# A change to a kernel

A Trainium2 kernel in raw Bass. Each change is traced through the code before it is run; then its result is given, and at the end why.

## The inputs

From the reference program:

~~~python
D_MODEL = 1024
BATCH = 1
SEQ = 128
DEPTH = 2
DEC_BATCH = 1
DEC_SEQ = 256
PAST_LEN = 128
GRID_W = 64
N_EVEN = (DEPTH + 1) // 2
N_ODD = DEPTH // 2
EPS = 1e-6
GLA_HEADS = 4
GLA_DK = D_MODEL // 16
GLA_DV = D_MODEL // 8
GLA_RANK = 16
GLA_CHUNK = 64
GLA_GATE_TAU = 16.0
GMLP_GROUPS = 4
GMLP_DIM = D_MODEL // 8
GMLP_CHUNK = 128
ATT_HEADS = 8
ATT_KV_HEADS = 2
HEAD_DIM = D_MODEL // ATT_HEADS
Q_BLOCK = 128
ROPE_THETA = 10000.0
MOE_GROUPS = 4
MOE_PER_GROUP = 8
N_EXPERTS = MOE_GROUPS * MOE_PER_GROUP
MOE_TOPK = 2
D_EXPERT = D_MODEL // 4
GLA_QK_W = GLA_HEADS * GLA_DK
GLA_V_W = GLA_HEADS * GLA_DV
GMLP_W = GMLP_GROUPS * GMLP_DIM
EVEN_SPLITS = (GLA_QK_W, 2 * GLA_QK_W, 2 * GLA_QK_W + GLA_V_W, 2 * GLA_QK_W + 2 * GLA_V_W,
               2 * GLA_QK_W + 2 * GLA_V_W + GLA_RANK, 2 * GLA_QK_W + 2 * GLA_V_W + 2 * GLA_RANK,
               2 * GLA_QK_W + 2 * GLA_V_W + 2 * GLA_RANK + GMLP_W)
EVEN_MIX = GLA_V_W + GMLP_W
ATT_Q_W = ATT_HEADS * HEAD_DIM
~~~

The reference program's inputs, by name, type and shape:

~~~text
x_prompt: float32 [1, 128, 1024]
x_sample: float32 [1, 256, 1024]
state_gla: float32 [1, 1, 2, 4, 64, 128]
cache_k: float32 [1, 1, 128, 2, 128]
cache_v: float32 [1, 1, 128, 2, 128]
c: float32 [1, 1024]
c_ctx: float32 [1024]
w_mod: float32 [2, 1024, 6144]
b_mod: float32 [2, 6144]
norm1_g: float32 [2, 1024]
norm2_g: float32 [2, 1024]
w_in_even: float32 [1, 1024, 2592]
w_gate_up: float32 [1, 2, 16, 256]
b_gate_up: float32 [1, 2, 256]
gla_norm_g: float32 [1, 128]
w_spatial: float32 [1, 4, 128, 128]
b_spatial: float32 [1, 4, 128]
w_out_even: float32 [1, 1024, 1024]
w_in_odd: float32 [1, 1024, 1536]
q_norm_g: float32 [1, 128]
k_norm_g: float32 [1, 128]
w_out_odd: float32 [1, 1024, 1024]
w_router_group: float32 [2, 1024, 4]
b_router_group: float32 [2, 4]
w_router_expert: float32 [2, 1024, 32]
b_router_expert: float32 [2, 32]
w_exp_gate: float32 [2, 32, 1024, 256]
w_exp_up: float32 [2, 32, 1024, 256]
w_exp_down: float32 [2, 32, 256, 1024]
final_norm_g: float32 [1024]
~~~

## The kernel

This version passes the check below. Parts that the changes do not touch are left out, as marked.

~~~python
from contextlib import ExitStack
import numpy as np
import concourse.bass as bass
from concourse import mybir
P = 128
D = 1024
KC = D // P
NB = 3
T = NB * P
EPS = 1e-6
COLS = 512
RING = 6
# ... lines 13 to 20 left out
PAIRS = N_EXP // 2
# ... lines 22 to 76 left out
}
# ... lines 78 to 84 stand in the diff
    for name, chunks in MOD_GROUPS.items():
        if name == group:
            return range(start, start + len(chunks))
        start += len(chunks)
def group_of(i):
    return next(name for name in MOD_GROUPS if i in mods(name))
def weight_chunks():
    def of(group):
        return [("mod", 2 * i + half) for i in mods(group) for half in range(2)]
    first = of("front") + [("even_in", 0), ("even_in", 1)]
    even = iter(of("even"))
# ... lines 96 to 98 left out
        elif step in ("g0", "vg0", "u0"):
            first.append(("even_in", {"g0": 2, "vg0": 3, "u0": 4}[step]))
    first += of("gate") + [("even_out", n) for n in range(2)] + of("norm_1") + of("router") + of("places")
    second = of("norm_2") + [("odd_in", n) for n in range(3)] + of("attention") + [("odd_out", n) for n in range(2)] + of("norm_3")
# ... lines 103 to 109 stand in the diff
def slot_of(j):
# ... lines 111 to 117 left out
def build(nc, d, outs):
    ctx = ExitStack()
    sems = {}
    def S(name):
        if name not in sems:
            sems[name] = ctx.enter_context(nc.semaphore(name))
        return sems[name]
    address = {}
    def sb(name, cols, dt=F32, parts=P):
        address[name] = (nc.sbuf_base + 31) // 32 * 32
        return ctx.enter_context(nc.sbuf_tensor(name, [parts, cols], dt))
    with ctx:
# ... lines 130 to 132 left out
        ht_t = sb("ht", KC * T)
# ... lines 134 to 136 left out
        ident = sb("ident", P)
        before = sb("before", P)
        iota = sb("iota", P)
        masks = sb("masks", len(LEVELS) * P, U8)
        ones = sb("ones", P)
# ... lines 142 to 146 left out
        psum = ctx.enter_context(nc.psum_tensor("psum", [P, 8, 512], F32))
        mod_rows = nc.dram_tensor("mod_rows", (2, 6, 2, D), F32, kind="Internal").ap()
        h_rows = [nc.dram_tensor(f"h_rows_{l}", (T, D), F32, kind="Internal").ap() for l in range(2)]
        X = x_t[:, :].rearrange("p (b n) -> p b n", b=NB)
        H = h_t[:, :].rearrange("p (b n) -> p b n", b=NB)
        HT = ht_t[:, :].rearrange("p (k t) -> p k t", k=KC)
        GS = gs_t[:, :].rearrange("p (a s n) -> p a s n", a=2, s=2)
        GT = gt_t[:, :].rearrange("p (s n) -> p s n", s=2)
        RC = ring[:, :].rearrange("p (r k n) -> p r k n", r=RING, k=KC)
        RG = ring[:, :].rearrange("p (r e k n) -> p r e k n", r=RING, e=2, k=KC)
        RD = ring[:, :].rearrange("p (r e k n) -> p r e k n", r=RING, e=2, k=2)
        RS = ring[:, :].rearrange("p (r e n) -> p r e n", r=RING, e=2)
        def bank(b):
            return psum[:, b, :]
# ... lines 161 to 163 left out
        class View:
            def __init__(self, base):
                self.at, self.base = 0, base
            def __call__(self, cols, pattern=None, parts=P, **sizes):
                v = self.base[0:parts, self.at:self.at + cols]
# ... lines 169 to 175 stand in the diff
        ln_rs, ln_rt, ln_v = sm(12), sm(12), sm(12)
# ... lines 177 to 185 left out
        QK = ve(4 * T, "p (c t) -> p c t", c=4)
        BF = ve(2 * T, "p (c t) -> p c t", c=2)
        BB = ve(2 * T, "p (c t) -> p c t", c=2)
        ATT = ve(12 * P, "p (i t) -> p i t", i=12)
        V = ve(NB * 512, "p (b n) -> p b n", b=NB)
        SG = ve(NB * 512, "p (b n) -> p b n", b=NB)
        VG = ve(NB * 512, "p (b n) -> p b n", b=NB)
# ... lines 193 to 196 left out
        WA = VG[:, 0:1, 0:256].rearrange("p o (k n) -> p (o k) n", k=KC)
# ... lines 198 to 216 left out
        UPD = [QK.rearrange("p c t -> p (c t)")[:, i * 512:(i + 1) * 512] for i in range(2)]
        vo = View(ar)
        QKV = vo(NB * 1536, "p (b n) -> p b n", b=NB)
# ... lines 220 to 226 left out
        ROPE_TMP = [SQ_QK[:, 0:512], SQ_QK[:, 512:1024], PR0[:, 0:512], PR0[:, 512:1024]]
        UPD_O = ROPE_TMP[0:2]
        QT = H[:, :, :].rearrange("p b n -> p (b n)").rearrange("p (h t) -> p h t", h=8)
        vg_ = View(gs_t)
        PR = [PR0.rearrange("p (h n) -> p h n", h=4), vg_(1536, "p (h n) -> p h n", h=4)]
        PT = vg_(1536, "p (k n) -> p k n", k=3)
        OT = HT
        vx = View(ar)
        XT = vx(KC * P, "p (k s) -> p k s", k=KC)
        XS = [vx(D) for _ in range(2)]
# ... lines 237 to 240 left out
        HTS = [vx(256, "p (k s) -> p k s", k=2) for _ in range(2)]
        WR = vx(KC * 36, "p (k n) -> p k n", k=KC)
        BR = vx(40)[0:1, 0:36]
# ... lines 244 to 267 left out
        tab = vx(3 * PLACES, "p (f c) -> p f c", f=3)
# ... lines 269 to 275 stand in the diff
            if name == "mod":
                l, part = MODS[n // 2]
# ... lines 278 to 293 left out
        def used_up(eng, j):
            name, n = CHUNKS[j]
            if name == "mod" and (n < 2 * FRONT or n % 2 == 0):
                eng.wait_ge(S("mod_part_ps"), n + 1)
            elif name == "mod":
                eng.wait_ge(S("rest_stored"), 32 * (n // 2 - FRONT + 1))
# ... lines 300 to 310 stand in the diff
            def load_chunk(j):
# ... lines 312 to 367 left out
        def _(pool):
            def load(dst, src, sem="consts"):
                pool.dma_start(dst, src).then_inc(S(sem), 16)
# ... lines 371 to 378 left out
            load(dest, d["k_dest"])
# ... lines 380 to 387 stand in the diff
                load(b_gate, d["b_gate_up"][0].rearrange("a (c p) -> p (a c)", p=P))
                load(b_spat, d["b_spatial"][0].rearrange("g t -> t g"))
            def store_mod(i, rows, sem):
                l, part = MODS[i]
# ... lines 392 to 398 left out
            for a in range(2):
                for h in range(GLA_HEADS):
                    r = 64 * (h % 2)
                    load(S0[r:r + 64, a, h, :], d["state_gla"][0, 0, a, h], "state_in")
# ... lines 403 to 409 stand in the diff
                load(WGU[a * GLA_RANK:(a + 1) * GLA_RANK, a * QK_W:(a + 1) * QK_W], d["w_gate_up"][0, a], "even_small")
# ... lines 411 to 432 left out
            def experts(l):
                u = 2 * l + 1
                def M(name):
                    return S(f"moe{l}_{name}")
# ... lines 437 to 449 left out
                def gather(q, v, static=False):
# ... lines 451 to 453 left out
                    pool.indirect_dma_start(XS[v], None, h_rows[l], bass.IndirectOffsetOnAxis(ap=from_row[v][:, 0:1].bitcast(U32), axis=0),
                                            bounds_check=T - 1, oob_is_err=False).then_inc(M(f"gathered_{v}"), 16)
                def pair(q, v):
                    pool.wait_ge(M("x_ps"), q * 2 + 2)
# ... lines 458 to 464 stand in the diff
# ... lines 465 to 473 left out
                for v in range(2):
                    pool.wait_ge(M(f"gathered_{v}"), R * 128 + 16)
# ... lines 476 to 482 stand in the diff
            load(GQ, d["q_norm_g"][0].rearrange("(o n) -> o n", o=1).broadcast_to([P, P]), "odd_small")
# ... lines 484 to 494 left out
# ... lines 495 to 501 stand in the diff
        @block.tensor
        def _(pe):
            def chunk(name, n):
# ... lines 505 to 515 stand in the diff
                    pe.wait_ge(S(f"ht_{half}"), NB * TURNS.index(u) + b + 1)
            def project(to, b, w, cols=COLS):
# ... lines 518 to 531 stand in the diff
                    if i >= 2:
                        pe.wait_ge(S("mod_part_sb"), i - 1)
                else:
                    to, sum_bank = MOD_BANKS[group_of(i)]
                    pe.wait_ge(S("mod_part_sb"), i)
                    if (to == sum_bank or scaled(i - 1)) and i > FRONT:
                        pe.wait_ge(S("rest_row_ready"), i - FRONT)
                for half in range(2):
                    w = chunk("mod", 2 * i + half)
                    for r in range(2):
                        for j in range(4):
                            k = 4 * r + j
                            mm = pe.matmul(psum[32 * j:32 * j + 32, to, :], cond_silu[:, k, 2 - 2 * half:34 - 2 * half], w[:, k, :],
                                           start=(half == 0 and r == 0), stop=(half == 1 and r == 1))
                    mm.then_inc(S("mod_part_ps"), 1)
            def mod_sum(i):
                l, part = MODS[i]
                bias = 12 * l + 2 * part
                gain = 24 + 4 * (part // 3) + 2 * l
                pe.wait_ge(S("mod_part_sb"), i + 1)
                if i < FRONT:
                    (to, gain_bank), parts = FRONT_BANKS[i], mod_part[i % 2]
                else:
                    gain_bank, to = MOD_BANKS[group_of(i)]
                    parts = rest_buffers(i)[0]
                    if i > FRONT:
                        pe.wait_ge(S("rest_row_ready"), i - FRONT)
                if scaled(i):
                    pe.matmul(psum[0:4, gain_bank, :], pick_bias[:, 2 * gain:2 * gain + 4], mod_bias[:, :], start=True, stop=True)
                pe.matmul(psum[0:4, to, :], pick[:, 0:4], parts, start=True, stop=False)
                pe.matmul(psum[0:4, to, :], pick_bias[:, 2 * bias:2 * bias + 4], mod_bias[:, :], start=False, stop=True).then_inc(S("mod_sum_ps"), 1)
            def mod_group(group):
                for i in mods(group):
                    mod_products(i)
                    mod_sum(i)
                pe.wait_ge(S("rest_row_ready"), mods(group)[-1] - FRONT + 1)
# ... lines 568 to 585 left out
# ... lines 586 to 592 stand in the diff
                for k in range(KC):
                    mm = pe.matmul(psum[:, c, 0:T], w[:, k, c * P:(c + 1) * P], HT[:, k, :], start=(k == 0), stop=(k == KC - 1))
                mm.then_inc(S("qk_ps"), 1)
            pe.wait_ge(S("even_first"), 16 * 3)
            for k in range(KC):
                mm = pe.matmul(psum[0:32, 4, 0:T], WA[:, k, :], HT[:, k, :], start=(k == 0), stop=(k == KC - 1))
            mm.then_inc(S("decay_in_ps"), 1)
            pe.wait_ge(S("even_first"), 16 * 3)
            pe.wait_ge(S("front_row_ready"), FRONT)
# ... lines 602 to 664 left out
            for b in range(NB):
                for h in range(GLA_HEADS):
# ... lines 667 to 669 left out
                    if b > 0:
# ... lines 671 to 673 left out
                        mm = pe.matmul(to, E2[:, 1, c, (b - 1) * P:b * P], bwd, start=False, stop=True)
                mm.then_inc(S("gla_out"), 1)
            pe.wait_ge(S("vg_normed"), 1)
# ... lines 677 to 703 stand in the diff
                pe.wait_ge(S("chosen"), l + 1)
                pe.matmul(psum[:, 6, 0:4 * 32], before[:, :], oh_sum, start=True, stop=False)
                for a in range(NB):
                    mm = pe.matmul(psum[:, 6, (a + 1) * 32:4 * 32], ones[:, :], oh_sum[:, a:a + 1, :].broadcast_to([P, NB - a, 32]),
# ... lines 708 to 713 left out
                for i in range(6):
                    mm = pe.matmul(psum[:, 7, 0:2 * PLACES], in_slot[:, i, :], in_pair[:, i], start=(i == 0), stop=(i == 5))
                mm.then_inc(S("table_ps"), 1)
# ... lines 717 to 722 stand in the diff
                            t = pe.transpose(psum[:, half, kk * P:(kk + 1) * P], XS[v][:, 4 * half + kk:D:KC], ident[:, :])
                        t.then_inc(M("x_ps"), 1)
                def combine(q, v):
# ... lines 726 to 728 left out
                    for c in range(6):
# ... lines 730 to 735 left out
                        pe.matmul(to, to_token[v][:, b * P:(b + 1) * P], Y_LO[:, cols], start=False, stop=True).then_inc(M("back_ps"), 1)
                def pair(q, v, first=False):
                    for a in range(2):
                        pe.wait_ge(M(f"in_{3 * v + a}"), landed(q, v))
# ... lines 740 to 745 stand in the diff
                                           start=(k == 0), stop=(k == KC - 1))
                    mm.then_inc(M("gate_up"), 1)
# ... lines 748 to 754 left out
                    if not first:
# ... lines 756 to 763 stand in the diff
                        for k in range(2):
                            for e in range(2):
                                mm = pe.matmul(psum[64 * e:64 * e + 64, 4 + n, :], HTS[v][:, k, 64 * e:64 * e + 64],
# ... lines 767 to 773 left out
                R = rounds_of(pe, l)
                with pe.Fori(1, R * (PAIRS // 2)) as i:
                    for v in range(2):
# ... lines 777 to 787 stand in the diff
                if i == 2:
                    pe.wait_ge(S("qkv_ready"), 1)
                if part == 1:
                    pe.wait_ge(S("qkv_ready"), 2 + b)
                cols = slice(256 * part, 256 * part + 256)
                project((4 + i) % 8, b, w[:, :, cols], 256).then_inc(S("odd_in_ps"), 1)
                if i == 2:
                    pe.wait_ge(S("qkv_ready"), 6)
# ... lines 796 to 852 left out
            for i in range(6):
# ... lines 854 to 857 left out
# ... lines 858 to 867 stand in the diff
            act.wait_ge(S("probs_t_used"), i + 1)
# ... lines 869 to 885 stand in the diff
                act.activation(y, v, ACT.Sqrt).then_inc(S("roots"), 1)
            def mod_part_copy(i):
                act.wait_ge(S("mod_part_ps"), 2 * i + 2)
                act.copy(rest_buffers(i)[0], bank(MOD_BANKS[group_of(i)][0])).then_inc(S("mod_part_sb"), 1)
            def mod_row_copy(i):
                part_bank, sum_bank = MOD_BANKS[group_of(i)]
                _, rows, gains = rest_buffers(i)
                act.wait_ge(S("mod_sum_ps"), i + 1)
                if scaled(i):
                    act.copy(gains, psum[0:4, part_bank, :])
                    act.activation(rows, psum[0:4, sum_bank, :], ACT.Identity, bias=1.0).then_inc(S("rest_row_ready"), 1)
                else:
                    act.copy(rows, psum[0:4, sum_bank, :]).then_inc(S("rest_row_ready"), 1)
            def mod_copies(chunks):
# ... lines 900 to 911 stand in the diff
            def spread_copies():
                for c in range(8):
                    part, half, stream = c // 4, c // 2 % 2, c % 2
                    act.wait_ge(S("spread_ps"), c + 1)
                    act.copy(GS[:, part, stream, half * COLS:(half + 1) * COLS], bank(6 + c % 2)).then_inc(S("spread_sb"), 1)
            for i in range(FRONT):
                act.wait_ge(S("mod_part_ps"), 2 * i + 2)
                if i >= 2:
# ... lines 920 to 929 stand in the diff
                act.mul(QK[:, c, :], psum[:, c, 0:T], GLA_DK ** -0.5).then_inc(S("qk_ready"), 1)
            act.wait_ge(S("decay_in_ps"), 1)
            act.copy(AT, psum[0:32, 4, 0:T]).then_inc(S("decay_in_ready"), 1)
# ... lines 933 to 979 left out
# ... lines 980 to 995 stand in the diff
# ... lines 996 to 1019 left out
                R = rounds_of(act, l)
                with act.Fori(1, R * (PAIRS // 2)) as i:
# ... lines 1022 to 1036 stand in the diff
                part, b = divmod(i - 6, 3)
                act.copy(QKV[:, b, D + 256 * part:D + 256 * part + 256], psum[:, (4 + i - 6) % 8, 0:256]).then_inc(S("qkv_ready"), 1)
# ... lines 1039 to 1065 left out
                    att_out(act, i - 2)
# ... lines 1067 to 1073 stand in the diff
            def link(ins):
                links[0] += 1
                ins.then_inc(S("dve_links"), 1)
                dve.wait_ge(S("dve_links"), links[0])
            def inverse_root(tag, v, y, t):
                dve.wait_ge(S("roots"), ROOTS.index(tag) + 1)
                link(dve.reciprocal(y, y))
# ... lines 1081 to 1123 stand in the diff
            dve.tensor_copy(pick_bias[:, :], pick[0:64, 4:4 + 2 * 32])
            dve.tensor_copy(mod_bias[:, :], bias_raw).then_inc(S("bias_ready"), 1)
            dve.wait_ge(S("bias_ready"), 1)
# ... lines 1127 to 1134 stand in the diff
                    link(dve.tensor_copy(front_row[i], gains))
# ... lines 1136 to 1215 left out
            dve.tensor_scalar(ln_v.rearrange("p (i o) -> p i o", o=1), BN[:, :, 7:8], EPS, None, ALU.add).then_inc(S("mean_squares"), 1)
# ... lines 1217 to 1246 left out
            dve.tensor_scalar(gla_ms, gla_ms, 1.0 / GLA_DV, EPS, ALU.mult, ALU.add).then_inc(S("mean_squares"), 1)
# ... lines 1248 to 1253 left out
            for g in range(GROUPS):
                dve.wait_ge(S("spatial_ps"), g + 1)
                cols = slice(g * P, (g + 1) * P)
# ... lines 1257 to 1269 stand in the diff
                link(dve.tensor_copy(LG.rearrange("p b n -> p (b n)"), psum[:, 7, 0:NB * 36]))
# ... lines 1271 to 1337 left out
                found = psum[:, 7, 0:PLACES]
                dve.tensor_copy(tab[:, 2, :], psum[:, 7, PLACES:2 * PLACES])
                link(dve.tensor_scalar(tab_tmp, found, 0.0, NOWHERE, ALU.is_equal, ALU.mult))
# ... lines 1341 to 1358 stand in the diff
# ... lines 1359 to 1394 left out
                R = rounds_of(dve, l)
# ... lines 1396 to 1411 stand in the diff
                dve.wait_ge(S("qkv_ready"), NB * (n + 1))
# ... lines 1413 to 1420 left out
                dve.tensor_scalar(q_ms[n], q_ms[n], 1.0 / HD, EPS, ALU.mult, ALU.add).then_inc(S("mean_squares"), 1)
# ... lines 1422 to 1442 left out
            for i in range(6):
# ... lines 1444 to 1453 left out
# ... lines 1454 to 1462 stand in the diff
# ... lines 1463 to 1476 left out
~~~

## The check

Each version is built for the chip and then run in the instruction-level simulator with its race detector on. The run must end, and the outputs must be finite and agree with the reference within bounds. A version can fail by a data race, a semaphore race, a deadlock, NaN or inf, wrong values, a read of memory that it has not written, or a refusal by the build. The simulator fills memory that was never written with NaN and refuses most reads of bytes that still belong to an earlier tile.

## Change 1, to the kernel above

~~~diff
--- before.py
+++ after.py
@@ -78,7 +78,7 @@
 MODS = [m for group in MOD_GROUPS.values() for m in group]
 FRONT = len(MOD_GROUPS["front"])
 FRONT_BANKS = [(2, 4), (3, 5), (6, 7)]
-MOD_BANKS = {"even": (4, 4), "gate": (7, 7), "norm_1": (4, 5), "router": (4, 5), "places": (4, 5), "norm_2": (2, 3), "attention": (2, 3), "norm_3": (6, 7)}
+MOD_BANKS = {"even": (4, 4), "gate": (7, 7), "norm_1": (0, 1), "router": (2, 3), "places": (2, 3), "norm_2": (2, 3), "attention": (2, 3), "norm_3": (0, 1)}
 EVEN_PLAN = ["part", "g0", "sum", "g1", 0, "g2", 1, "vg0", 2, "vg1", 3, "vg2", 4, "u0", 5, "u1", 6, "u2", 7]
 def mods(group):
     start = 0
@@ -103,7 +103,8 @@
     return first, second
 FIRST, SECOND = weight_chunks()
 CHUNKS = FIRST + SECOND
-ROOTS = ["norm_0", "ln", "gla", "norm_1", "norm_2", "qk_0", "qk_1", "qk_2", "norm_3", "norm_4"]
+ROOTS = (["norm_0_0", "norm_0_1", "norm_0_2", "ln", "gla", "norm_1_0", "norm_1_1", "norm_1_2", "norm_2_0", "norm_2_1", "norm_2_2"]
+         + ["qk_0", "qk_1", "qk_2", "norm_3_0", "norm_3_1", "norm_3_2", "norm_4_0", "norm_4_1", "norm_4_2"])
 TURNS = [0, "cat", 1, 2, 3]
 EVEN_COLS = [0, 2 * QK_W, 2 * QK_W + V_W, 2 * QK_W + 2 * V_W + 2 * GLA_RANK + 512, 2 * QK_W + 2 * V_W + 2 * GLA_RANK]
 A_COL = 2 * QK_W + 2 * V_W
@@ -169,7 +170,7 @@
                 self.at += cols
                 return v.rearrange(pattern, **sizes) if pattern else v
         sm = View(small)
-        ss, ms, rs, rt = sm(3), sm(3), sm(3), sm(3)
+        ss, ms, rs, rt = sm(6), sm(3), sm(3), sm(3)
         b_gate = sm(4)
         b_spat = sm(4)
         gla_ms, gla_rs, gla_rt = sm(12), sm(12), sm(12)
@@ -269,7 +270,7 @@
         from_row = [vx(1) for _ in range(2)]
         token = [vx(2) for _ in range(2)]
         ACC = ht_t[:, :].rearrange("p (b n) -> p b n", b=NB)
-        UPD_M = [XT.rearrange("p k s -> p (k s)"), XS[0]]
+        UPD_M = [XT.rearrange("p k s -> p (k s)")[:, n * 512:(n + 1) * 512] for n in range(2)]
         iota32 = iota[:, 0:32]
         def col_src(j):
             name, n = CHUNKS[j]
@@ -300,11 +301,11 @@
             elif name == "even_in":
                 eng.wait_ge(S(("qk_ps", "v_ps", "g_ps", "vg_ps", "u_ps")[n]), (4, 3, 3, 3, 3)[n])
             elif name == "even_out":
-                eng.wait_ge(S("even_out_ps"), NB * (n + 1))
+                eng.wait_ge(S("even_out_ps"), 2 * NB - 1 + n)
             elif name == "odd_in":
                 eng.wait_ge(S("odd_in_ps"), (3, 6, 12)[n])
             else:
-                eng.wait_ge(S("odd_out_ps"), NB * (n + 1))
+                eng.wait_ge(S("odd_out_ps"), 2 * NB - 1 + n)
         block = ctx.enter_context(nc.Block())
         @block.sync
         def _(sp):
@@ -380,8 +381,8 @@
             load(MASKS_F32, d["k_masks"].rearrange("p l t -> p (l t)"), "even_first")
             def load_router(l):
                 with nc.allow_non_contiguous_dma(reason="router weights"):
-                    load(WR[:, :, 0:4], d["w_router_group"][l].rearrange("(p k) n -> p k n", k=KC), "router_in")
-                    load(WR[:, :, 4:36], d["w_router_expert"][l].rearrange("(p k) n -> p k n", k=KC), "router_in")
+                    load(WR[:, :, 0:4], d["w_router_group"][l].rearrange("(k p) n -> p k n", k=KC), "router_in")
+                    load(WR[:, :, 4:36], d["w_router_expert"][l].rearrange("(k p) n -> p k n", k=KC), "router_in")
                     load(BR[:, 0:4], d["b_router_group"][l].rearrange("(o n) -> o n", o=1), "router_in")
                     load(BR[:, 4:36], d["b_router_expert"][l].rearrange("(o n) -> o n", o=1), "router_in")
             with nc.allow_non_contiguous_dma(reason="small vectors by channel"):
@@ -403,7 +404,7 @@
             for i in range(2, FRONT):
                 pool.wait_ge(S("front_row_ready"), i + 1)
                 store_mod(i, front_row[i], "front_stored")
-            pool.wait_ge(S("h_ready"), NB)
+            pool.wait_ge(S("h_ready"), 2 * NB)
             pool.memset(WGU, 0.0).then_inc(S("pool_steps"), 1)
             pool.wait_ge(S("pool_steps"), 3)
             for a in range(2):
@@ -458,7 +459,7 @@
                     pool.sem_inc(S("pool_waited"), 1)
                     gather(q + 2, v)
                 pool.wait_ge(M("rows_cleared"), 3)
-                pool.wait_ge(S("h_stored"), 16 * (l + 1))
+                pool.wait_ge(S("h_stored"), 16 * NB * (l + 1))
                 pool.wait_ge(S("table_ready"), l + 1)
                 for q in range(2):
                     gather(q, q, static=True)
@@ -476,7 +477,7 @@
                 pool.sem_inc(S("pool_waited"), 1)
             experts(0)
             store_rest("norm_2")
-            pool.wait_ge(S("x_updated"), NB * 2)
+            pool.wait_ge(S("x_updated"), 2 * NB * 2)
             load(CK, d["cache_k"][0, 0].rearrange("t g n -> t (g n)"), "odd_small")
             load(CV, d["cache_v"][0, 0].rearrange("t g n -> t (g n)"), "odd_small")
             load(ROPE, d["k_rope"], "odd_small")
@@ -495,7 +496,7 @@
             experts(1)
             load(GS[:, 0, 0, :], d["final_norm_g"].rearrange("(o n) -> o n", o=1).broadcast_to([P, D]), "rows_in")
             for b in range(NB):
-                pool.wait_ge(S("h_ready"), NB * 4 + b + 1)
+                pool.wait_ge(S("h_ready"), 2 * NB * 4 + b + 1)
                 dst = outs["y_prompt"][0] if b == 0 else outs["y_sample"][0, (b - 1) * P:b * P]
                 pool.dma_start(dst, H[:, b, :]).then_inc(S("stored"), 16)
             pool.wait_ge(S("stored"), 16 * 9)
@@ -505,11 +506,20 @@
                 j = CHUNKS.index((name, n))
                 pe.wait_ge(S(f"chunk_in_{slot_of(j)}"), 16 * fills_of(j))
                 return RC[:, slot_of(j)]
-            def turn(b, ready, count):
+            def turn(b, first_bank, ready, count):
                 pe.wait_ge(S(ready), count)
                 for half in range(2):
                     for kk in range(4):
-                        t = pe.transpose(psum[:, 2 * b + half, kk * P:(kk + 1) * P], H[:, b, 4 * half + kk:D:KC], ident[:, :])
+                        t = pe.transpose(psum[:, first_bank + half, kk * P:(kk + 1) * P], H[:, b, 4 * half + kk:D:KC], ident[:, :])
+                    t.then_inc(S("turned"), 1)
+            def turn_for_router(u, b):
+                if b > 0:
+                    transposed(u, b - 1)
+                for half in range(2):
+                    pe.wait_ge(S("h_ready"), 2 * NB * u + 2 * b + half + 1)
+                    for kk in range(4):
+                        k = 4 * half + kk
+                        t = pe.transpose(psum[:, 4 + half, kk * P:(kk + 1) * P], H[:, b, k * P:(k + 1) * P], ident[:, :])
                     t.then_inc(S("turned"), 1)
             def transposed(u, b=NB - 1):
                 for half in ("top", "low"):
@@ -518,14 +528,10 @@
                 for k in range(KC):
                     mm = pe.matmul(psum[:, to, 0:cols], HT[:, k, b * P:(b + 1) * P], w[:, k, :], start=(k == 0), stop=(k == KC - 1))
                 return mm
-            def turn_and_project(u, ready, counts, w, sem):
-                turn(0, ready, counts[0])
-                turn(1, ready, counts[1])
-                for b in range(NB):
-                    transposed(u, b)
-                    project((6 + b) % 8, b, w).then_inc(S(sem), 1)
-                    if b == 0:
-                        turn(2, ready, counts[2])
+            def project_out(first, last, w, sem):
+                for c in range(first, last):
+                    b, n = divmod(c, 2)
+                    project((6, 7, 0, 1, 2, 3)[c], b, w[n]).then_inc(S(sem), 1)
             def mod_products(i):
                 if i < FRONT:
                     to = i % 2
@@ -586,7 +592,7 @@
             mod_sum(2)
             pe.wait_ge(S("mod_part_sb"), FRONT)
             for b in range(NB):
-                turn(b, "h_ready", b + 1)
+                turn(b, 2 * b, "h_ready", 2 * b + 2)
             transposed(0)
             w = chunk("even_in", 0)
             for c in range(4):
@@ -677,27 +683,34 @@
             for g in range(GROUPS):
                 pe.matmul(psum[:, 3 + g, 0:T], WST[:, g, :], VG[:, :, g * P:(g + 1) * P], start=True, stop=True).then_inc(S("spatial_ps"), 1)
             mod_group("gate")
-            turn_and_project("cat", "cat_ready", (1, 1, 1), chunk("even_out", 0), "even_out_ps")
-            w = chunk("even_out", 1)
             for b in range(NB):
-                project(1 + b, b, w).then_inc(S("even_out_ps"), 1)
+                turn(b, 2 * b, "cat_ready", 1)
+            w = [chunk("even_out", n) for n in range(2)]
+            for b in range(2):
+                transposed("cat", b)
+                project_out(2 * b, 2 * b + 2, w, "even_out_ps")
+            transposed("cat", 2)
+            project_out(4, 5, w, "even_out_ps")
+            turn_for_router(1, 0)
+            project_out(5, 6, w, "even_out_ps")
             def experts(l):
                 u = 2 * l + 1
                 def M(name):
                     return S(f"moe{l}_{name}")
-                mod_group(f"norm_{u}")
-                turn(0, "h_ready", NB * u + 1)
-                turn(1, "h_ready", NB * u + 2)
                 pe.wait_ge(S("router_in"), 16 * 4 * (l + 1))
-                for b in range(NB):
+                def logits(b):
                     transposed(u, b)
                     to = psum[:, 7, b * 36:(b + 1) * 36]
                     for k in range(KC):
                         pe.matmul(to, HT[:, k, b * P:(b + 1) * P], WR[:, k, :], start=(k == 0), stop=False)
-                    mm = pe.matmul(to, ones[0:1, :], BR, start=False, stop=True)
-                    if b == 0:
-                        turn(2, "h_ready", NB * u + 3)
-                mm.then_inc(S("logits_ps"), 1)
+                    return pe.matmul(to, ones[0:1, :], BR, start=False, stop=True)
+                logits(0)
+                turn_for_router(u, 1)
+                mod_products(mods(f"norm_{u}")[0])
+                logits(1)
+                turn_for_router(u, 2)
+                logits(2).then_inc(S("logits_ps"), 1)
+                mod_sum(mods(f"norm_{u}")[0])
                 if l == 0:
                     mod_products(mods("router")[0])
                 pe.wait_ge(M("rows_cleared"), 3)
@@ -717,6 +730,8 @@
                 if l == 0:
                     mod_sum(mods("places")[0])
                 def turn_rows(q, v, first=False):
+                    if first and q == 0:
+                        pe.wait_ge(S("rest_row_ready"), mods(f"norm_{u}")[0] - FRONT + 1)
                     pe.wait_ge(M(f"gathered_{v}"), 16 if first else (q - v) * 8 + 16)
                     for half in range(2):
                         for kk in range(4):
@@ -740,6 +755,8 @@
                     pe.wait_ge(M("x_sb"), q * 2 + 2)
                     if not first:
                         pe.wait_ge(M("hidden"), q)
+                    elif l == 0:
+                        pe.wait_ge(S("rest_row_ready"), mods("places")[0] - FRONT + 1)
                     for k in range(KC):
                         for e in range(2):
                             mm = pe.matmul(psum[64 * e:64 * e + 64, 2, :], XT[:, k, 64 * e:64 * e + 64], RG[:, 3 * v:3 * v + 2, e, k, :],
@@ -756,8 +773,6 @@
                         combine(q - 1, 1 - v)
                     pe.wait_ge(M("hidden_t"), q + 1)
                     pe.wait_ge(M(f"in_{3 * v + 2}"), landed(q, v))
-                    if first and l == 0:
-                        pe.wait_ge(S("rest_row_ready"), mods("places")[0] - FRONT + 1)
                     if not first:
                         pe.wait_ge(M("added"), q * 6 - 2)
                     for n in range(2):
@@ -777,11 +792,23 @@
                         pair(i * 2 + v, v)
                 combine(R * PAIRS - 1, 1)
             experts(0)
-            mod_group("norm_2")
-            turn_and_project(2, "h_ready", [NB * 2 + b + 1 for b in range(NB)], chunk("odd_in", 0), "odd_in_ps")
+            gate, gain = mods("norm_2")
+            mod_products(gate)
+            mod_sum(gate)
+            mod_products(gain)
+            w = chunk("odd_in", 0)
+            for b in range(NB):
+                if b > 0:
+                    transposed(2, b - 1)
+                turn(b, 0, "h_ready", 2 * NB * 2 + 2 * b + 2)
+                transposed(2, b)
+                project(4 + b, b, w).then_inc(S("odd_in_ps"), 1)
+                if b == 0:
+                    mod_sum(gain)
             w = chunk("odd_in", 1)
+            pe.wait_ge(S("rest_row_ready"), gain - FRONT + 1)
             for b in range(NB):
-                project(1 + b, b, w).then_inc(S("odd_in_ps"), 1)
+                project((7, 2, 3)[b], b, w).then_inc(S("odd_in_ps"), 1)
             w = chunk("odd_in", 2)
             for i in range(6):
                 part, b = divmod(i, 3)
@@ -858,10 +885,10 @@
                 turn_probs(i)
             att_values(5)
             pe.wait_ge(S("att_out_ready"), 6)
-            for n in range(2):
-                w = chunk("odd_out", n)
-                for b in range(NB):
-                    project(3 * n + b, b, w).then_inc(S("odd_out_ps"), 1)
+            w = [chunk("odd_out", n) for n in range(2)]
+            project_out(0, 5, w, "odd_out_ps")
+            turn_for_router(3, 0)
+            project_out(5, 6, w, "odd_out_ps")
             experts(1)
         def att_out(act, i):
             b, g = divmod(i, 2)
@@ -869,17 +896,16 @@
             act.copy(OT[:, 4 * g:4 * g + 4, b * P:(b + 1) * P], bank(7).rearrange("p (h t) -> p h t", h=4)).then_inc(S("att_out_ready"), 1)
         @block.scalar
         def _(act):
-            def norm(u):
-                norm_squares(u)
-                inverse_root(f"norm_{u}", ms, rs)
-            def norm_squares(u):
-                if u == 0:
-                    act.wait_ge(S("x_loaded"), 32)
-                for b in range(NB):
-                    if u > 0:
-                        act.wait_ge(S("x_updated"), NB * (u - 1) + b + 1)
-                    a = act.activation(H[:, b, :], X[:, b, :], ACT.Square, accum_out=ss[:, b:b + 1])
+            def norm_block(u, b):
+                for n in range(2):
+                    if u == 0:
+                        act.wait_ge(S("x_loaded"), 32)
+                    else:
+                        act.wait_ge(S("x_updated"), 2 * NB * (u - 1) + 2 * b + n + 1)
+                    cols = slice(n * 512, (n + 1) * 512)
+                    a = act.activation(H[:, b, cols], X[:, b, cols], ACT.Square, scale=D ** -0.5, accum_out=ss[:, 2 * b + n:2 * b + n + 1])
                 a.then_inc(S("squares"), 1)
+                inverse_root(f"norm_{u}_{b}", ms[:, b:b + 1], rs[:, b:b + 1])
             def inverse_root(tag, v, y):
                 n = ROOTS.index(tag) + 1
                 act.wait_ge(S("mean_squares"), n)
@@ -900,12 +926,12 @@
                 for i in chunks:
                     mod_part_copy(i)
                     mod_row_copy(i)
-            def ht_copies(u, both=True):
-                for b in range(NB):
-                    for half in range(2 if both else 1):
-                        act.wait_ge(S("turned"), 6 * TURNS.index(u) + 2 * b + half + 1)
-                        act.copy(HT[:, 4 * half:4 * half + 4, b * P:(b + 1) * P],
-                                 bank(2 * b + half).rearrange("p (k t) -> p k t", k=4)).then_inc(S(("ht_top", "ht_low")[half]), 1)
+            def ht_block(u, b, both=True):
+                first_bank = {0: 2 * b, "cat": 2 * b, 2: 0}.get(u, 4)
+                for half in range(2 if both else 1):
+                    act.wait_ge(S("turned"), 6 * TURNS.index(u) + 2 * b + half + 1)
+                    act.copy(HT[:, 4 * half:4 * half + 4, b * P:(b + 1) * P],
+                             bank(first_bank + half).rearrange("p (k t) -> p k t", k=4)).then_inc(S(("ht_top", "ht_low")[half]), 1)
             act.wait_ge(S("cond_in"), 32)
             act.wait_ge(S("cond_zero"), 1)
             act.activation(cond_silu[:, :, 2:4], cond, ACT.Silu).then_inc(S("cond_ready"), 1)
@@ -920,10 +946,11 @@
                     act.wait_ge(S("mod_sum_ps"), i - 1)
                 act.copy(mod_part[i % 2], bank(i % 2)).then_inc(S("mod_part_sb"), 1)
                 if i == 1:
-                    norm_squares(0)
-                    inverse_root("norm_0", ms, rs)
+                    for b in range(NB):
+                        norm_block(0, b)
                     spread_copies()
-            ht_copies(0)
+            for b in range(NB):
+                ht_block(0, b)
             act.wait_ge(S("front_stored"), 32 * (FRONT - 2))
             for c in range(2):
                 act.wait_ge(S("qk_ps"), c + 1)
@@ -980,16 +1007,26 @@
             act.copy(O.rearrange("p b n -> p (b n)"), psum[:, 0:3, :].rearrange("p b n -> p (b n)")).then_inc(S("o_ready"), 1)
             inverse_root("gla", gla_ms, gla_rs)
             mod_copies(mods("gate"))
-            ht_copies("cat", both=False)
+            for b in range(NB):
+                ht_block("cat", b, both=False)
             def experts(l):
                 u = 2 * l + 1
                 def M(name):
                     return S(f"moe{l}_{name}")
-                norm(u)
-                mod_copies(mods(f"norm_{u}"))
-                ht_copies(u)
-                act.wait_ge(S("h_ready"), NB * (u + 1))
-                act.dma_start(h_rows[l].rearrange("(b p) n -> p b n", p=P), H).then_inc(S("h_stored"), 16)
+                def store_rows(b):
+                    act.wait_ge(S("h_ready"), 2 * NB * u + 2 * b + 2)
+                    act.dma_start(h_rows[l][b * P:(b + 1) * P, :], H[:, b, :]).then_inc(S("h_stored"), 16)
+                norm_block(u, 0)
+                norm_block(u, 1)
+                ht_block(u, 0)
+                store_rows(0)
+                norm_block(u, 2)
+                ht_block(u, 1)
+                store_rows(1)
+                mod_part_copy(mods(f"norm_{u}")[0])
+                ht_block(u, 2, both=False)
+                store_rows(2)
+                mod_row_copy(mods(f"norm_{u}")[0])
                 act.wait_ge(S("router_sub"), l + 1)
                 act.activation(g_tmp, g_tmp, ACT.Exp)
                 act.activation(rival[:, :, 0:1], rival[:, :, 1:2], ACT.Exp).then_inc(S("router_exp"), 1)
@@ -1022,15 +1059,22 @@
                     for v in range(2):
                         pair(i * 2 + v, v)
             experts(0)
-            mod_copies(mods("norm_2")[:1])
-            norm(2)
-            mod_copies(mods("norm_2")[1:])
-            ht_copies(2)
+            gate, gain = mods("norm_2")
+            mod_part_copy(gate)
+            norm_block(2, 0)
+            mod_row_copy(gate)
+            mod_part_copy(gain)
+            ht_block(2, 0)
+            norm_block(2, 1)
+            mod_row_copy(gain)
+            ht_block(2, 1)
+            norm_block(2, 2)
+            ht_block(2, 2)
             for i in range(12):
                 act.wait_ge(S("odd_in_ps"), i + 1)
                 if i < 6:
                     n, b = divmod(i, 3)
-                    act.copy(QKV[:, b, n * 512:(n + 1) * 512], bank((6 + i) % 8)).then_inc(S("qkv_ready"), 1)
+                    act.copy(QKV[:, b, n * 512:(n + 1) * 512], bank((4, 5, 6, 7, 2, 3)[i])).then_inc(S("qkv_ready"), 1)
                     if b == 2:
                         inverse_root(f"qk_{n}", q_ms[n], q_rs[n])
                     continue
@@ -1067,7 +1111,8 @@
             att_out(act, 4)
             att_out(act, 5)
             experts(1)
-            norm(4)
+            for b in range(NB):
+                norm_block(4, b)
         @block.vector
         def _(dve):
             links = [0]
@@ -1081,43 +1126,42 @@
                 link(dve.scalar_tensor_tensor(t, y, -0.5, y, ALU.mult, ALU.mult))
                 link(dve.tensor_tensor(t, t, v, ALU.mult))
                 link(dve.scalar_tensor_tensor(y, t, 1.5, y, ALU.add, ALU.mult))
-            def norm(u):
-                norm_means(u)
-                norm_apply(u)
-            def norm_means(u):
-                dve.wait_ge(S("squares"), u + 1)
-                if u > 0:
-                    dve.wait_ge(S("x_updated"), NB * u)
-                dve.tensor_scalar(ms, ss, 1.0 / D, EPS, ALU.mult, ALU.add).then_inc(S("mean_squares"), 1)
-            def norm_apply(u):
-                inverse_root(f"norm_{u}", ms, rs, rt)
+            def norm_root(u, b):
+                dve.wait_ge(S("squares"), NB * u + b + 1)
+                mean, root = ms[:, b:b + 1], rs[:, b:b + 1]
+                dve.scalar_tensor_tensor(mean, ss[:, 2 * b:2 * b + 1], EPS, ss[:, 2 * b + 1:2 * b + 2], ALU.add, ALU.add).then_inc(S("mean_squares"), 1)
+                inverse_root(f"norm_{u}_{b}", mean, root, rt[:, b:b + 1])
+            def norm_block(u, b):
+                norm_root(u, b)
+                norm_apply(u, b)
+            def norm_apply(u, b):
+                root = rs[:, b:b + 1]
                 if u == 0:
                     dve.wait_ge(S("spread_sb"), 8)
                 else:
                     dve.wait_ge(S("rows_in"), 16 * u)
-                for b in range(NB):
-                    s = min(b, 1)
-                    gain = GS[:, 1, s, :] if u < 4 else GS[:, 0, 0, :]
-                    a = dve.scalar_tensor_tensor(H[:, b, :], X[:, b, :], rs[:, b:b + 1], gain, ALU.mult, ALU.mult)
-                    if u == 4:
-                        a.then_inc(S("h_ready"), 1)
-                        continue
-                    link(a)
-                    dve.tensor_tensor(H[:, b, :], H[:, b, :], GS[:, 0, s, :], ALU.add).then_inc(S("h_ready"), 1)
-            def ht_copies(u):
-                for b in range(NB):
-                    dve.wait_ge(S("turned"), 6 * TURNS.index(u) + 2 * b + 2)
-                    dve.tensor_copy(HT[:, 4:8, b * P:(b + 1) * P], bank(2 * b + 1).rearrange("p (k t) -> p k t", k=4)).then_inc(S("ht_low"), 1)
-            def update(u, ps, bank_of, buf):
+                if u == 4:
+                    dve.scalar_tensor_tensor(H[:, b, :], X[:, b, :], root, GS[:, 0, 0, :], ALU.mult, ALU.mult).then_inc(S("h_ready"), 1)
+                    return
+                s = min(b, 1)
+                for n in range(2):
+                    cols = slice(n * 512, (n + 1) * 512)
+                    link(dve.scalar_tensor_tensor(H[:, b, cols], X[:, b, cols], root, GS[:, 1, s, cols], ALU.mult, ALU.mult))
+                    dve.tensor_tensor(H[:, b, cols], H[:, b, cols], GS[:, 0, s, cols], ALU.add).then_inc(S("h_ready"), 1)
+            def ht_low(u, b, at):
+                dve.wait_ge(S("turned"), 6 * TURNS.index(u) + 2 * b + 2)
+                dve.tensor_copy(HT[:, 4:8, b * P:(b + 1) * P], bank(at).rearrange("p (k t) -> p k t", k=4)).then_inc(S("ht_low"), 1)
+            def update(u, ps, buf):
                 dve.wait_ge(S("gate_in"), 16 * (u + 1))
                 for c in range(6):
-                    n, b = divmod(c, 3)
+                    b, n = divmod(c, 2)
                     cols = slice(n * 512, (n + 1) * 512)
                     dve.wait_ge(S(ps), c + 1)
-                    link(dve.tensor_tensor(buf[c % 2], bank(bank_of(c)), GT[:, min(b, 1), cols], ALU.mult))
-                    a = dve.tensor_tensor(X[:, b, cols], X[:, b, cols], buf[c % 2], ALU.add)
+                    link(dve.tensor_tensor(buf[n], bank((6, 7, 0, 1, 2, 3)[c]), GT[:, min(b, 1), cols], ALU.mult))
+                    dve.tensor_tensor(X[:, b, cols], X[:, b, cols], buf[n], ALU.add).then_inc(S("x_updated"), 1)
                     if n == 1:
-                        a.then_inc(S("x_updated"), 1)
+                        norm_block(u + 1, b)
+                ht_low(u + 1, 2, 5)
             dve.memset(ones[:, :], 1.0)
             dve.memset(cond_silu, 0.0).then_inc(S("cond_zero"), 1)
             dve.wait_ge(S("mod_small"), 16 * 7)
@@ -1127,8 +1171,10 @@
             dve.tensor_tensor(mod_bias[32:64, :], bias_raw[32:64, :], mod_bias[32:64, :], ALU.subtract).then_inc(S("bias_ready"), 1)
             for i in range(FRONT):
                 if i == 2:
-                    norm_means(0)
-                    norm_apply(0)
+                    for b in range(NB):
+                        norm_root(0, b)
+                    for b in range(NB):
+                        norm_apply(0, b)
                 dve.wait_ge(S("mod_sum_ps"), i + 1)
                 sums, gains = (psum[0:4, to, :] for to in FRONT_BANKS[i])
                 if scaled(i):
@@ -1257,13 +1303,13 @@
                 a = dve.scalar_tensor_tensor(H[:, :, 512 + g * P:512 + (g + 1) * P], psum[:, 3 + g, 0:T].rearrange("p (b c) -> p b c", b=NB),
                                              b_spat[:, g:g + 1], U[:, :, cols], ALU.add, ALU.mult)
             a.then_inc(S("cat_ready"), 1)
-            ht_copies("cat")
-            update(0, "even_out_ps", lambda c: (6 + c) % 8, UPD)
+            for b in range(NB):
+                ht_low("cat", b, 2 * b + 1)
+            update(0, "even_out_ps", UPD)
             def experts(l):
                 u = 2 * l + 1
                 def M(name):
                     return S(f"moe{l}_{name}")
-                norm(u)
                 def wide(v, n):
                     return v.rearrange("p (b o) -> p b o", o=1).broadcast_to([P, NB, n])
                 dve.wait_ge(S("logits_ps"), l + 1)
@@ -1341,18 +1387,20 @@
                 link(dve.scalar_tensor_tensor(tab[:, 1, :], found, -1.0, tab_tmp, ALU.add, ALU.add))
                 link(dve.tensor_scalar(tab_tmp, tab[:, 1, :], float(T), float(-T), ALU.is_ge, ALU.mult))
                 dve.tensor_tensor(tab[:, 0, :], tab[:, 1, :], tab_tmp, ALU.add).then_inc(S("table_ready"), 1)
+                def add_half(q, c, first=False):
+                    b, n = divmod(c, 2)
+                    dve.wait_ge(M("back_ps"), q * 6 + c + 1)
+                    acc = ACC[:, b, n * 512:(n + 1) * 512]
+                    found = bank((6, 7, 4, 5, 6, 7)[c])
+                    if first:
+                        dve.tensor_copy(acc, found).then_inc(M("added"), 1)
+                    else:
+                        dve.tensor_tensor(acc, acc, found, ALU.add).then_inc(M("added"), 1)
                 def add_back(q, first=False):
+                    if not first:
+                        dve.wait_ge(M("added"), q * 6)
                     for c in range(6):
-                        b, n = divmod(c, 2)
-                        dve.wait_ge(M("back_ps"), q * 6 + c + 1)
-                        if not first and c == 0:
-                            dve.wait_ge(M("added"), q * 6)
-                        acc = ACC[:, b, n * 512:(n + 1) * 512]
-                        found = bank((6, 7, 4, 5, 6, 7)[c])
-                        if first:
-                            dve.tensor_copy(acc, found).then_inc(M("added"), 1)
-                        else:
-                            dve.tensor_tensor(acc, acc, found, ALU.add).then_inc(M("added"), 1)
+                        add_half(q, c, first)
                 def column(field, q, static):
                     return tab[:, field:field + 1, q:q + 1] if static else tab[:, field:field + 1, bass.ds(q, 1)]
                 def one(v):
@@ -1396,16 +1444,28 @@
                 with dve.Fori(1, R * (PAIRS // 2)) as i:
                     for v in range(2):
                         pair(i * 2 + v, v)
-                add_back(R * PAIRS - 1)
-                dve.wait_ge(M("added"), R * (PAIRS * 6))
+                dve.wait_ge(M("added"), R * (PAIRS * 6) - 6)
                 dve.wait_ge(S("gate_in"), 16 * (u + 1))
                 dve.wait_ge(M("x_sb"), R * (PAIRS * 2) + 2)
-                dve.wait_ge(M("gathered_0"), R * 128 + 16)
-                for b in range(NB):
-                    link(dve.tensor_tensor(UPD_M[b % 2], ACC[:, b, :], GT[:, min(b, 1), :], ALU.mult))
-                    dve.tensor_tensor(X[:, b, :], X[:, b, :], UPD_M[b % 2], ALU.add).then_inc(S("x_updated"), 1)
+                def update_block(b):
+                    dve.wait_ge(M("added"), R * (PAIRS * 6) - 4 + 2 * b)
+                    for n in range(2):
+                        cols = slice(n * 512, (n + 1) * 512)
+                        link(dve.tensor_tensor(UPD_M[n], ACC[:, b, cols], GT[:, min(b, 1), cols], ALU.mult))
+                        dve.tensor_tensor(X[:, b, cols], X[:, b, cols], UPD_M[n], ALU.add).then_inc(S("x_updated"), 1)
+                last = R * PAIRS - 1
+                add_half(last, 0)
+                add_half(last, 1)
+                update_block(0)
+                add_half(last, 2)
+                add_half(last, 3)
+                norm_block(u + 1, 0)
+                add_half(last, 4)
+                add_half(last, 5)
+                for b in (1, 2):
+                    update_block(b)
+                    norm_block(u + 1, b)
             experts(0)
-            norm(2)
             dve.wait_ge(S("odd_small"), 16 * 5)
             for n in range(3):
                 heads_ = KV_HEADS if n == 2 else 4
@@ -1454,9 +1514,8 @@
                 if i >= 1:
                     dve.wait_ge(S("probs_t_used"), i)
                 dve.tensor_copy(PT[:, 0:blocks_, :], psum[:, 4:4 + blocks_, :]).then_inc(S("probs_t_ready"), 1)
-            update(2, "odd_out_ps", lambda c: c, UPD_O)
+            update(2, "odd_out_ps", UPD_O)
             experts(1)
-            norm(4)
 _INS = ["x_prompt", "x_sample", "state_gla", "cache_k", "cache_v", "c", "c_ctx", "w_mod", "b_mod", "norm1_g", "norm2_g",
         "w_in_even", "w_gate_up", "b_gate_up", "gla_norm_g", "w_spatial", "b_spatial", "w_out_even", "w_in_odd", "q_norm_g",
         "k_norm_g", "w_out_odd", "w_router_group", "b_router_group", "w_router_expert", "b_router_expert", "w_exp_gate",
~~~

### Trace

1. Hunks in order.
- MOD_BANKS: norm_1 and norm_3 move to (0,1), router and places to (2,3).
- ROOTS gets one tag per norm and block; `ss` grows from 3 to 6 columns; `UPD_M` becomes two 512-column halves of XT.
- used_up thresholds for even_out and odd_out become 5 and 6.
- Router weights load as `(k p)`. Pool waits follow `h_ready` at 6 per norm, `h_stored` at 48 per layer and `x_updated` at 6 per update.
- PE: `turn` takes a bank; `turn_for_router` (banks 4, 5) and `project_out` (banks 6,7,0,1,2,3) are new; router logits interleave with turns. Norm 2 turns into banks 0 and 1, and odd_in projects into 4,5,6 and then 7,2,3.
- ACT: per-block squares, `ht_block`, per-block row stores, new QKV source banks.
- DVE: per-block means and roots, half-width `h_ready`, update fused with norm, split final add-back.

2. Root arithmetic. ACT squares with `scale=D ** -0.5`, so each half accumulates sum(x²)/1024. DVE forms `ss0 + EPS + ss1`, which is the mean plus EPS. The `squares` increment sits on the second activation, and DVE waits for NB*u+b+1: 1 at first, 4 for norm_1_0, 15 for norm_4_2. Tags are visited by both engines in ROOTS order. Values agree.

3. Router layout. `turn_for_router` transposes H[:, b, k*P:(k+1)*P], so HT[p,k,t] is channel k*128+p. WR is loaded `(k p)`, channel k*128+p too. The other turns keep stride KC. Expert rows still come from XS with stride KC. The contraction matches.

4. Could even-out banks collide? c=0,1 write 6 and 7. Bank 6 held spatial group 3, read before `cat_ready`; bank 7 held the gate sums, covered by `rest_row_ready`. c=2,3 write 0 and 1 after `transposed("cat", 0)`. c=4 and 5 write 2 and 3 after `transposed("cat", 1)`. The router turn takes 4 and 5 after `transposed("cat", 2)`. Each write has its wait.

5. Could the fused update deadlock? PE issues c=0..4, then waits for h_ready 7, which DVE reaches after c=0,1. The second half needs 8. DVE then needs c=2..5, and c=5 follows the turn with no further dependency. ACT needs x_updated 4 before `ht_block(1,0)`, also supplied by issued projections. Progress holds.

6. Norm_1 modulation uses banks 0 and 1 after `turn_for_router(1,1)`, which waits for h_ready 9 and 10, both after DVE read c=2 and c=3 from those banks. Router modulation writes bank 2 after logits(2), behind the read of c=4. The first row turn into banks 0 and 1 waits on norm_1's `rest_row_ready`, and the first gate_up into bank 2 waits on places'. These close.

7. For the router turns, ht_low is incremented by ACT for blocks 0 and 1 and by DVE for block 2. DVE's copy waits for `turned` of block 2, which PE issues only after `transposed(u, 1)`. The increments are therefore ordered.

8. MoE end. DVE reads banks 6,7,4,5,6,7. `project(4)` for odd_in waits for h_ready 14, given after add_half(last,2) and add_half(last,3). Bank 6 is projected after block 1's norm and more, past add_half(last,4). UPD_M over XT is guarded by `x_sb` at R*PAIRS*2+2, and XS[0] is no longer written, so dropping the gathered_0 wait loses nothing.

9. Does mod_sum(gain), placed after the first turn, block h_ready 14? That needs the rows for norm 2 not to depend on gain. The row loads are left out. The names (gate, gain) and the twelve chunks in order of need put norm 2's rows in router and places. No printed line makes a cycle.

10. Next the odd_in banks. Pass 0 writes 4,5,6, pass 1 writes 7,2,3, and ACT reads `bank((4, 5, 6, 7, 2, 3)[i])`, which agrees. Pass 2 is unchanged: `project((4 + i) % 8, ...)` writes 4,5,6,7,0,1. Its waits are unchanged too: at i=2 `wait_ge(S("qkv_ready"), 1)`, and for part 1 `2 + b`. In the old layout the first six results lay in 6,7,0,1,2,3, so banks 4 and 5 were free, bank 6 needed count 1, and banks 7,0,1 needed 2,3,4. Those numbers fit exactly.

11. In the new layout pass 2, i=0 writes bank 4, whose reader is ACT copy 0; that needs qkv_ready 1 and nothing is waited for. i=1 writes bank 5 and needs 2, with no wait. i=2 writes bank 6 and needs 3 but waits for 1. i=3 writes bank 7 and needs 4 but waits for 2.

12. Does another line order ACT copy 0 before PE i=0? ACT runs `ht_block(2, 2)` and then copy 0. PE's last waits on ACT are `transposed(2, 2)`, satisfied by ht_block(2,2), and `rest_row_ready` of gain, given before ht_block(2,1). Both are given before copy 0. `chunk("odd_in", 2)` waits on a DMA fill; for odd_in, `used_up` waits on PE's own `odd_in_ps`, not on qkv_ready. `project` contains no wait. The printed path from `for i in range(6)` to the project call is complete.

13. So PE may start writing bank 4 while ACT is reading it. The sides are psum[:, 4, 0:256] written and bank(4) whole read, all 128 partitions. The Trainium skill's PSUM page says TensorE and ScalarE on one bank and quadrant at once is a collision, not arbitrated. Three 512-column projections give ACT time, but time is no ordering. If ACT lags, the values are overwritten too.

14. The odd-out end repeats the even pattern: the router turn uses banks 4 and 5, and project_out uses 6,7,0,1,2,3 after att_out_ready 6. Some attention lines are left out; nothing printed there fails sooner.

15. Ranking: the norm, update and router changes close on printed waits. The stale `qkv_ready` thresholds leave banks 4 to 7 unordered in layer 1's input projection, on every schedule as far as ordering goes. The race detector is expected to report PE's write to bank 4 against ACT's QKV copy before any output is compared.

Verdict before the run: it fails with a data race (chance of passing: 7 in 100).

### Result

The version failed with a data race.

~~~text
RaceCondition: Single-core race (core 0)
WRITE(ht) without proper synchronization with prior op READ(ht) which is DVE instruction #530, but this WRITE is only synchronized with DVE instructions through #527.
Prior Instruction I-3910 : DVE TensorTensor wait:S[moe0_added]>=R[DVE_tmp_3907] out=[dt.float32@arena_set:[[11264, 128], [1, 512]]] in=[dt.float32@ht_set+1024:[[3072, 128], [1, 512]], dt.float32@gate_rows_set+1024:[[2048, 128], [1, 512]]] op=AluOpType.mult  update:S[dve_links]++1
Current Instruction I-2867 : ACT TensorCopy wait:S[turned]>=19 out=[dt.float32@ht_set:[[3072, 128], [384, 4], [1, 128]]] in=[dt.float32@psum_set:[[4096, 128], [1, 512]]]  update:S[ht_top]++1
~~~

## Trying a fix

`ACC` and `HT` are two views of `ht`. ACT's write, `turned>=19`, is the first copy of `ht_block(2, 0)`: columns 0, 384, 768 and 1152, 128 each. DVE's read at 1024, 512 wide, is `ACC` block 1, n=0, in `update_block(1)`; 1152 to 1279 is common. The new split lets `norm_block(u + 1, 0)` give h_ready 14 before blocks 1 and 2 are updated, so the turn and copy may start early. The copies must follow x_updated 12. A bare wait before `ht_block(2, 0)` would deadlock: DVE's `norm_block(2, 1)`, ahead of `update_block(2)`, needs ACT's later squares. ACT's `norm_block(2, 2)` already waits for 12, so both remaining norms move ahead. Separately, the stale bank waits of steps 10 to 13 are mended: copies 0 to 3 read banks 4 to 7, needing counts 1 to 4.

~~~diff
--- before.py
+++ after.py
@@ -813,8 +813,6 @@
             for i in range(6):
                 part, b = divmod(i, 3)
-                if i == 2:
-                    pe.wait_ge(S("qkv_ready"), 1)
-                if part == 1:
-                    pe.wait_ge(S("qkv_ready"), 2 + b)
+                if i < 4:
+                    pe.wait_ge(S("qkv_ready"), i + 1)
                 cols = slice(256 * part, 256 * part + 256)
                 project((4 + i) % 8, b, w[:, :, cols], 256).then_inc(S("odd_in_ps"), 1)
@@ -1065,9 +1063,9 @@
             mod_row_copy(gate)
             mod_part_copy(gain)
+            norm_block(2, 1)
+            norm_block(2, 2)
             ht_block(2, 0)
-            norm_block(2, 1)
             mod_row_copy(gain)
             ht_block(2, 1)
-            norm_block(2, 2)
             ht_block(2, 2)
             for i in range(12):
~~~

ACT passes x_updated 12 before any norm-2 copy into `HT`, so every `ACC` read is behind it. Norms 1 and 2 need only DVE's updates and rows already present, while `mod_row_copy(gain)` still follows `ht_block(2, 0)`, which PE needs before `mod_sum(gain)`; no cycle appears. Banks 4 to 7 now wait for their own readers, and i=4 and i=5 stand behind count 6. The risk is a further fault in left-out attention or load lines during layer 1. Chance of passing: 73 in 100.

The patched version passed the check.

The pass bears out that the `ht` race is gone and that the reordered copies cause no deadlock; the patched version was not run on a chip. The race is cured with more order than needed: `ht_block(2, 0)` also follows norm 2_2's root. "The copies must follow x_updated 12" is too strong for the copies into `HT[:, 0:4]`: they end at column 1535, inside `ACC` block 1's first half, and need only count 9. The copies into `HT[:, 4:8]` need 12, since k=6 and k=7 lie in `ACC` block 2. Block 0's projection reads all eight k, so it cannot overlap the updates of blocks 1 and 2 while the two views cut the shared buffer differently. DVE's `update_block` calls for blocks 1 and 2 could instead both precede the norms of those blocks, with an ACT wait for 12; no run tested that. For bank 7 the new wait is spare: the printed wait for `qkv_ready` 6 already ordered it. No run tested the bank hunk alone.

## Why change 1 failed

Two views of one buffer that cut it differently share bytes across block numbers, so a write of block 0 in one view must follow the last read of the bytes it shares with every block it meets in the other. Before the change all blocks were updated before `norm(2)`, so every `ACC` read preceded any `h_ready` of that norm. The rule comes from the code and the message. The Trainium skill's architecture page says engines run independently and unsynced access to one memory is a real hazard, so a chip could get corrupted sums (not run).

The trace in hindsight. The forecast was right, but by a wrong cause: it rested on `qkv_ready`, and step 8 never compared `ACC` with `HT` over `ht_t`. Step 15's expected report, "PE's write to bank 4", is false: the message names `ht`. The bank race in steps 10 to 13 is real by the printed code for banks 4, 5 and 6, though no message reports it; the patched version closes it with `pe.wait_ge(S("qkv_ready"), i + 1)`. False in step 11 is "needs 4 but waits for 2", and in step 15 "banks 4 to 7 unordered": after i=2, PE waits for `qkv_ready` 6, so bank 7 is ordered. False too is step 15's claim that the norm, update and router changes "close on printed waits": the split update and norm at the end of the experts is what races. Step 13's "Three 512-column projections" undercounts: after `transposed(2, 2)` PE issues four, into banks 6, 7, 2 and 3, before pass 2. Step 9 rested on left-out row loads; the patched version keeps `mod_sum(gain)` after the first turn and ran to the end, so no deadlock lies there.

To carry over. When a phase is split into blocks so that the next one starts early, compute each block's byte range in every view of a shared buffer, and check that block 0's new writes either miss what later blocks still read or are ordered after those reads.
